# A change to a kernel

A Trainium2 kernel in Tile. Each change is traced through the code before it is run; then its result is given, and at the end why.

## The inputs

From the reference program:

~~~python
D_MODEL = 1024
BATCH = 1
SEQ = 2048
DEPTH = 1
HEAD_DIM = 64
HEADS_PER_GROUP = 8
DILATION_GROUPS = ((128, 1), (512, 4), (2048, 16))
N_GROUPS = len(DILATION_GROUPS)
ATTN_QKV_WIDTH = N_GROUPS * HEADS_PER_GROUP * HEAD_DIM
ATTN_OUT_WIDTH = HEADS_PER_GROUP * HEAD_DIM
BAND_BLOCK = 128
ROPE_THETA = 10000.0
LRU_WIDTH = 1024
LRU_BLOCKS = 16
LRU_BLOCK_WIDTH = LRU_WIDTH // LRU_BLOCKS
CONV_WIDTH = 4
LRU_C = 8.0
N_BRANCHES = 2
SPLIT_SIZES = (ATTN_QKV_WIDTH, ATTN_QKV_WIDTH, ATTN_QKV_WIDTH, ATTN_OUT_WIDTH,
               LRU_WIDTH, LRU_WIDTH, N_BRANCHES * D_MODEL)
IN_WIDTH = sum(SPLIT_SIZES)
SPLIT_POINTS = [int(v) for v in np.cumsum(SPLIT_SIZES)[:-1]]
DEEPNORM_ALPHA = (2.0 * DEPTH) ** 0.25
DEEPNORM_BETA = (8.0 * DEPTH) ** -0.25
LN_EPS = 1e-5
NEG_INF = -1e30
kernel_name = "hybrid_dilated_attn_rglru_deepnorm"
~~~

The reference program's inputs, by name, type and shape:

~~~text
x: float32 [1, 2048, 1024]
w_in: float32 [1, 1024, 9216]
b_in: float32 [1, 9216]
conv_w: float32 [1, 4, 1024]
conv_b: float32 [1, 1024]
lru_wr: float32 [1, 16, 64, 64]
lru_br: float32 [1, 1024]
lru_wi: float32 [1, 16, 64, 64]
lru_bi: float32 [1, 1024]
lru_lambda: float32 [1, 1024]
w_attn_proj: float32 [1, 512, 1024]
w_lru_proj: float32 [1, 1024, 1024]
w_out: float32 [1, 1024, 1024]
b_out: float32 [1, 1024]
ln_gain: float32 [1, 1024]
ln_bias: float32 [1, 1024]
~~~

## The kernel

This version passes the check below. Parts that the changes do not touch are left out, as marked.

~~~python
from contextlib import ExitStack
import concourse.bass as bass
import concourse.tile as tile
from concourse import mybir
from concourse.masks import make_identity
from concourse._compat import with_exitstack
F32 = mybir.dt.float32
F32R = mybir.dt.float32r
AF = mybir.ActivationFunctionType
ALU = mybir.AluOpType
PSUM = bass.MemoryType.PSUM
DRAM = bass.MemoryType.DRAM
P = 128
S = 2048
D = 1024
KT = 8
NCH = 4
CH = 512
HP = 4
NEG = 1e30
ALPHA = 2.0 ** 0.25
EPS = 1e-5
FT_Q, FT_K, FT_V = 0, 12, 24
FT_GA, FT_U, FT_GL, FT_MA, FT_MB = 36, 40, 48, 56, 64
@with_exitstack
def hybrid_block_kernel(ctx: ExitStack, tc: tile.TileContext, a: dict, out: bass.AP):
    nc = tc.nc
    sp, act, dve, pool, pe = nc.sync, nc.scalar, nc.vector, nc.gpsimd, nc.tensor
    def flat(t):
# ... lines 30 to 41 stand in the diff
    wo_scr = [dram.tile([P, D], F32, name=f"wo_scr{k}") for k in range(8)]
    u_scr = [dram.tile([P, CH], F32, name=f"u_scr{i}") for i in range(8)]
    cst = ctx.enter_context(tc.tile_pool(name="cst", bufs=1))
    ident = cst.tile([P, P], F32, name="ident")
    make_identity(nc, ident)
    mask = cst.tile([P, 256], F32, name="mask")
    pool.memset(mask, 0.0)
    pool.affine_select(out=mask[:, 0:P], in_=mask[:, 0:P], pattern=[[1, P]],
                       compare_op=ALU.is_ge, fill=NEG, base=0, channel_multiplier=-1)
    pool.affine_select(out=mask[:, P:256], in_=mask[:, P:256], pattern=[[-1, P]],
                       compare_op=ALU.is_ge, fill=NEG, base=0, channel_multiplier=1)
    b72 = cst.tile([P, 72], F32, name="b72")
    act.dma_start(b72, a["b_in"])
    bh = cst.tile([P, 72], F32, name="bh")
# ... lines 56 to 60 left out
    X = ctx.enter_context(tc.tile_pool(name="X", bufs=1))
    def big(slot, shape, dt, name):
        return (Y if slot[0] == "Y" else Z if slot[0] == "Z" else X).tile(shape, dt, name=name, tag=slot)
    now = {"n": 0}
    late, pe_late = [], []
    def later(lag, fn):
        late.append((now["n"] + lag, fn))
    def pe_later(lag, fn):
        pe_late.append((now["n"] + lag, fn))
    def run(queue):
        due = [x for x in queue if x[0] <= now["n"]]
        queue[:] = [x for x in queue if x[0] > now["n"]]
        for _, fn in due:
            fn()
    E = mybir.EngineType
    ctx.enter_context(tc.manual_schedule(engines={E.PE, E.Activation, E.DVE, E.Pool, E.SP}))
    UNIT = {1: "A11", 2: "A12", 3: "S4", 4: "A22", 5: "S1", 6: "S2", 7: "S3"}
    BLK = {1: "B11", 2: "B21", 3: "B22", 4: "T4", 5: "T1", 6: "T2", 7: "T3"}
# ... lines 79 to 81 left out
    stA = ctx.enter_context(ExitStack())
    sl_p = stA.enter_context(tc.tile_pool(name="sl_p", bufs=1))
    ps = stA.enter_context(tc.tile_pool(name="ps", bufs=2, space=PSUM))
# ... lines 85 to 88 left out
    def take(name, dt=F32R):
        if not vacant:
            raise RuntimeError(f"no slot at {now['n']}: {[x[1].name if hasattr(x[1],'name') else x[1] for x in home.values()]} chains {len(chains)}")
        i = vacant.pop(0)
        t = sl_p.tile([P, CH], dt, tag=f"s{i}", name=name)
        home[id(t)] = (i, t)
        return t
    def give(*ts):
        for t in ts:
            vacant.append(home.pop(id(t))[0])
    def give_sent(*ts):
        for t in ts:
            later(2, lambda t=t: give(t))
    lo_vacant = list(range(NL))
    def take_lo(name):
        i = lo_vacant.pop(0)
        return i, sl_p.tile([P, 2, CH], F32R, tag=f"lo{i}", name=name)
# ... lines 106 to 112 left out
    class Ask:
        def __init__(self, lag=1, need=0, keep=3, cond=None, **eng):
            self.lag, self.need, self.cond, self.eng = lag, need and need + keep, cond, eng
    def spend(**eng):
        for k, v in eng.items():
# ... lines 118 to 121 left out
    def run_chains():
        for ch in list(chains):
            while True:
                t, ask, gen, rank = ch
                if now["n"] < t + ask.lag or len(vacant) < ask.need:
# ... lines 127 to 137 left out
    XB = {}
    xr = {}
    def new_block(n):
        XB[n] = big(XSLOT[n], [P, 4, 2, CH], F32R, f"x{n}") if XSLOT[n] != "XA" else \
            sl_p.tile([P, 4, 2, CH], F32R, tag="XA", name=f"x{n}")
    def hi_lo(n, kk, src, eng=dve):
        t = XB[n][:, kk]
        act.activation(t[:, 0], src, AF.Copy)
        eng.tensor_tensor(out=t[:, 1], in0=src, in1=flat(t[:, 0]), op=ALU.subtract)
# ... lines 147 to 153 left out
        eng.tensor_tensor(out=out, in0=in0, in1=in1, op=op)
# ... lines 155 to 165 left out
    def sums(s):
        def add(n, x, y):
            t = raw[s, n] = take(f"{n}_{s}", F32)
            tt(pool if plan[s][0] and n == "S4" else dve, t, raw[s, x], raw[s, y], ALU.add)
        if plan[s][0]:
            add("S1", "A21", "A22")
            spend(DVE=.9)
        add("S2", "S1", "A11")
        add("S4", "S2", "A12")
# ... lines 175 to 178 left out
    def sum3(s):
        t = raw[s, "S3"] = raw.pop((s, "A21"))
        tt(dve, t, t, raw[s, "A11"], ALU.add)
        spend(DVE=.9)
    def prep_w(s, j):
        n = units_of(s)[j]
        r = raw.pop((s, n))
        h = take(f"h{n}_{s}")
        act.activation(h, r, AF.Copy)
        spend(ACT=.66)
        if (s, j // 2) not in LO:
            LO[s, j // 2] = take_lo(f"l{j}_{s}")
        l = LO[s, j // 2][1][:, j % 2]
        if plan[s][2] is None or not plan[s][0]:
            eng = pool if j % 2 == 0 and s not in (0, 1, len(seq)) else dve
            tt(eng, l, r, flat(h), ALU.subtract)
            if eng is pool:
# ... lines 196 to 200 left out
        if plan[s][2] and not plan[s][0] and (j % 2 or j == 6):
            jj = j - j % 2
            t = LO[s, j // 2][1][:, 0:j - jj + 1]
            later(2, lambda: sp.dma_start(wl_scr[plan[s][3]][:, jj:j + 1], flat(t)))
    def load_lo(s, j):
        t = LO[s, j // 2] = take_lo(f"l{j}_{s}")
        n = 1 if j == 6 else 2
        sp.dma_start(flat(t[1][:, 0:n]), wl_scr[plan[s][3]][:, j:j + n])
    def units_of(s):
        return ("A11", "A12", "A21", "A22") if plan[s][2] is None else [UNIT[p] for p in plan[s][2]]
# ... lines 211 to 213 left out
    def qk_chain(rw, f, c):
# ... lines 215 to 217 left out
        nm = f"{f}_{c}"
        yield Ask(need=1)
        sw = take("sw" + nm)
        for b in range(4):
            sp.dma_start(flat(sw)[32 * b:32 * b + 32], flat(rw)[32 * (b ^ 1):32 * (b ^ 1) + 32])
        yield Ask(lag=2, DVE=1.2 if c < 2 else 1.0, POOL=1.7)
        cos, sin = CS[c % 2]
        tt(dve, flat(rw), flat(rw), cos, ALU.mult)
        tt(pool, flat(sw), flat(sw), sin, ALU.mult)
        yield Ask(lag=1, need=1 if g else 0, DVE=1.2 if g else 1.0)
        if g == 0:
            rp = rw
            tt(dve, flat(rp), flat(rw), flat(sw), ALU.add)
            give(sw)
        else:
            rp = take("rp" + nm)
            v, r = "p (j r) -> p j r", 4 if g == 1 else 16
            tt(dve, blocks(flat(rp), g), flat(rw).rearrange(v, r=r), flat(sw).rearrange(v, r=r), ALU.add)
            give(rw, sw)
        if not isq:
            yield Ask()
            sp.dma_start(qk_scr["k", u][:, c * CH:(c + 1) * CH], flat(rp))
            give_sent(rp)
            return
        yield Ask(need=1, ACT=.66, DVE=.9)
        hi = take("hi" + nm)
        act.activation(hi, flat(rp), AF.Copy, scale=0.125)
        dve.scalar_tensor_tensor(out=rp, in0=flat(rp), scalar=0.125, in1=flat(hi), op0=ALU.mult, op1=ALU.subtract)
        yield Ask()
        for t, part in ((hi, "qh"), (rp, "ql")):
            dst = qk_scr[part, u]
            if g == 2:
                sp.dma_start(dst.rearrange("p (r i) -> p r i", r=16)[:, :, 32 * c:32 * c + 32],
                             flat(t).rearrange("p (r i) -> p r i", r=16))
# ... lines 252 to 261 stand in the diff
        st = {}
        def turn():
            tp = st["tp"] = ps.tile([P, 4, P], F32, tag="t", name=f"vtp{f}_{c}", bufs=2)
            for b in range(4):
                pe.transpose(tp[:, b, :], flat(vt)[:, b * P:(b + 1) * P], ident)
            give(vt)
        yield Ask(cond=lambda: tog["n"] < 2)
        tog["n"] += 1
# ... lines 270 to 279 stand in the diff
        yield Ask()
        sp.dma_start(dst, t)
        give_sent(t)
    def mg_chain(y, sgn, f, c, bank=None):
        i = f - FT_MA
        if bank is None:
            yield Ask(lag=0, ACT=.66)
        act.activation(y, y if bank is None else bank, AF.Tanh, scale=0.5 * sgn, bias=bh[:, f:f + 1])
        if now["n"] >= base[NQ - 1]:
            act.dma_start(mg_scr[i * P:(i + 1) * P, c * CH:(c + 1) * CH], y)
            give(y)
            return
        if base[len(seq) - 2] + 3 <= now["n"] < base[len(seq) + 2]:
            act.dma_start(mg_scr[i * P:(i + 1) * P, c * CH:(c + 1) * CH], y)
# ... lines 294 to 299 left out
    def silu_chain(y, sgn, f, c):
        yield Ask(lag=0, ACT=1.32, need=1)
        t = take(f"si{f}_{c}", F32)
        act.activation(t, y, AF.Tanh, scale=0.5 * sgn, bias=bh[:, f:f + 1])
        act.activation(y, y, AF.Identity, scale=0.5 * sgn, bias=bh[:, f:f + 1])
        yield Ask(DVE=.75)
        dve.scalar_tensor_tensor(out=y, in0=t, scalar=1.0, in1=y, op0=ALU.add, op1=ALU.mult)
        give(t)
        cs = slice(c * CH, (c + 1) * CH)
        if f < FT_U:
            i = f - FT_GA
            yield Ask()
            sp.dma_start(ga_scr[i * P:(i + 1) * P, cs], y)
            give_sent(y)
        else:
# ... lines 315 to 319 left out
            sp.dma_start(hb_scr[i * P:(i + 1) * P, cs], y)
            give_sent(y)
    lrn = cst.tile([P, 4, 8], F32, name="lrn")
    ubs = sl_p.tile([P, 8, 5, 5], F32, name="ubs")
    hst = sl_p.tile([P, 8, 2], F32, name="hst")
    ub_free = [sl_p.tile([P, CH + 4], F32, name=f"ub{j}") for j in range(3)]
    GLG, GW = {}, {}
    begun, gated, done = ({i: 0 for i in range(8)} for _ in range(3))
    gate = {"busy": False, "live": 0}
    put_off = (0, 2, 4, 6)
    def lru(i, c, ub):
        nm = f"{i}_{c}"
        f = FT_U + i
        if c == 1 and i in put_off:
            yield Ask(lag=0, need=1, keep=1, cond=lambda: len(ub_free) > 1)
            ub = ub_free.pop(0)
            sp.dma_start(ub[:, 3:3 + CH], u_scr[i])
        bring_gw = c in ((0, 1) if i in put_off else (0, 2))
        if bring_gw:
            yield Ask(lag=0, need=1, keep=1)
            gr = take("gr" + nm, F32)
            sp.dma_start(gr[:, 0:P], a["wr"][i])
            sp.dma_start(gr[:, P:2 * P], a["wi"][i])
        if c == 1 and i in put_off:
            yield Ask(lag=4)
        yield Ask(lag=0, need=1, keep=6, cond=lambda: gate["live"] < 2 and begun[i] == c, ACT=1.3, DVE=2.7)
        gate["live"] += 1
        begun[i] += 1
        v = take("v" + nm, F32)
        act.activation(ub[:, 0:3], ubs[:, i, c, 0:3], AF.Copy)
        act.activation(v, ub[:, 0:CH], AF.Identity, scale=lrn[:, 0, i:i + 1], bias=lr[:, 4, i:i + 1])
        for j in range(1, 4):
            dve.scalar_tensor_tensor(out=v, in0=ub[:, j:j + CH], scalar=lrn[:, j, i:i + 1], in1=v,
                                     op0=ALU.mult, op1=ALU.add)
        act.activation(ubs[:, i, c + 1, 0:3], ub[:, CH:CH + 3], AF.Copy)
        ub_free.append(ub)
        if bring_gw:
            yield Ask(ACT=.4, DVE=.4, lag=2, need=1, keep=1)
            w = GW[i] = take("gw" + nm)
            act.activation(w[:, 0:2 * P], gr[:, 0:2 * P], AF.Copy)
            tt(dve, w[:, 2 * P:], gr[:, 0:2 * P], flat(w[:, 0:2 * P]), ALU.subtract)
            give(gr)
        yield Ask(lag=0, cond=lambda: gated[i] == c)
# ... lines 363 to 367 left out
        yield Ask(lag=2, cond=lambda: not gate["busy"])
# ... lines 369 to 382 left out
        yield Ask(lag=2, need=3, keep=1, ACT=3.3, DVE=.75)
# ... lines 384 to 387 left out
        act.activation(e, tr, AF.Exp, scale=sp2n[:, i:i + 1], bias=sp2n[:, i:i + 1])
        act.activation(e, e, AF.Identity, scale=0.5, bias=half_t)
        act.activation(tr, tr, AF.Tanh, scale=sp2[:, i:i + 1], bias=sp2[:, i:i + 1])
# ... lines 391 to 400 left out
        act.activation(tr, tr, AF.Identity, bias=one_t)
# ... lines 402 to 434 left out
        for p, (kind, f0, f1) in enumerate(seq):
            plan.append((h, ((f0, kind), (f1, kind)), None if p == 0 else EDGE if p == len(seq) - 1 else FIRST if p == 1 else MID, p, kind))
    NQ = len(plan)
    ticks = [8 if pl[2] is None else 7 for pl in plan]
    base = [sum(ticks[:s]) for s in range(NQ + 1)]
# ... lines 440 to 445 left out
    def result(s, fi, c, bank, u):
        kind = plan[s][4]
        f = plan[s][1][fi][0]
        sgn = -1.0 if fi else 1.0
        nm = f"{f}_{c}"
# ... lines 451 to 478 left out
    def product(s, j):
        order = plan[s][2]
        if order is None:
            fi, k, c = PLAIN[j]
            n, x, first, last, end = f"A{fi + 1}{k + 1}", XB[f"B{k + 1}{c + 1}"], k == 0, k == 1, c == 1
        else:
            n, x, first, last, end = UNIT[order[j]], XB[BLK[order[j]]], True, True, True
# ... lines 486 to 503 left out
    def evacuate(s, j):
        half, _, order, _, _ = plan[s]
        b = Q["b"]
        c0, c1 = 2 * half, 2 * half + 1
# ... lines 508 to 569 left out
    for s, pl in enumerate(plan):
        if pl[0] and pl[4] == "ug":
# ... lines 572 to 574 left out
            at(base[s] - 12, lambda i=i: start_chain(lru(i, 1, None)))
# ... lines 576 to 582 left out
    def comb(kk):
        r11, r12, r22 = (xr["c" + b, kk] for b in ("B11", "B12", "B22"))
        tt(dve, r11, r11, r12, ALU.subtract)
        tt(dve, r12, r22, r12, ALU.subtract)
        tt(dve, r22, r11, r22, ALU.add)
        spend(DVE=2.1)
    def comb4(kk):
        tt(dve, xr["cB21", kk], xr["cB22", kk], xr["cB21", kk], ALU.subtract)
# ... lines 591 to 601 left out
    def bring(t, b, c):
        at(t - 3, lambda: [keep_raw(b, c, kk) for kk in K4])
        at(t, lambda: [one_block(b, kk) for kk in K4])
    E0 = base[len(seq)] - 7
    for t, b, c in ((2, "B11", 2), (3, "B21", 2), (6, "B12", 3), (7, "B22", 3)):
        bring(E0 + t, b, c)
# ... lines 608 to 613 left out
    for f in range(8):
        at(base[len(seq) + 16 + f], lambda f=f: sp.dma_start(wf_scr[f], a["w_f1"][f]))
        at(base[len(seq) + 24 + f], lambda f=f: sp.dma_start(wo_scr[f], a["w_out"][f * P:(f + 1) * P]))
# ... lines 617 to 626 left out
    at(base[len(seq)] - 10, drop_cs)
    at(base[len(seq)] + 12, lambda: load_cs(1))
    HALF = (slice(0, 64), slice(64, P))
    USLOT = (("X3", "X2"), ("X0", "X4"), ("Y0", "X1"))
    VSLOT = {(0, 0): "X5", (2, 0): "Y1", (1, 0): "Y2", (0, 1): "X5", (2, 1): "Y1", (1, 1): "Y2"}
    units = {}
    def unit(u):
        return (0, 2, 1)[u % 3], u // 3
    def unit_parts(u):
        qs, ks = USLOT[u % 3]
        g, hp = unit(u)
        q = {n: qk_scr[n, 4 * g + hp] for n in ("qh", "ql", "k")}
        units[u] = [None, None]
        def k_part(j):
            cols = slice(j * S // 2, (j + 1) * S // 2)
            def split(t):
                K = units[u][1]
                if u == 0:
                    act.activation(K[:, 0, t], flat(K[:, 1, t]), AF.Copy)
                    eng = dve
                else:
                    pool.tensor_copy(K[:, 0, t], flat(K[:, 1, t]))
                    eng = pool
                eng.tensor_tensor(out=K[:, 1, t], in0=flat(K[:, 1, t]), in1=flat(K[:, 0, t]), op=ALU.subtract)
            def fn():
                if j == 0:
                    units[u][1] = big(ks, [P, 2, S], F32R, f"B{u}")
# ... lines 654 to 660 stand in the diff
                if i == 0:
                    units[u][0] = big(qs, [P, 2, S], F32R, f"A{u}")
                sp.dma_start(flat(units[u][0][:, i]), q[n])
            return fn
        return [k_part(0), k_part(1), q_part(0, "qh"), q_part(1, "ql")]
    VT = {}
    def v_parts(g, j):
        src = v_scr[g][j]
# ... lines 669 to 675 stand in the diff
                elif g == 1:
                    sp.dma_start(V[:, 4 * i:4 * i + 4], src[i * CH:(i + 1) * CH].rearrange("(j r) f -> j r f", r=4))
                else:
                    sp.dma_start(V[:, 4 * i:4 * i + 4], src.rearrange("(i r) f -> i r f", r=16)[:, 4 * i:4 * i + 4])
            return fn
        return [part(i) for i in range(4)]
    def scales():
        lam = lr[:, 7, :]
        yield Ask(lag=1, DVE=.4)
        t = [cst.tile([P, 8], F32, name=f"spt{i}") for i in range(4)]
        dve.tensor_scalar(out=t[0], in0=lam, scalar1=-1.0, scalar2=None, op0=ALU.mult)
        dve.tensor_tensor(out=t[1], in0=lam, in1=t[0], op=ALU.min)
        act.activation(t[1], t[1], AF.Exp)
        yield Ask(lag=1, DVE=.4)
        dve.tensor_scalar(out=t[2], in0=t[1], scalar1=2.0, scalar2=None, op0=ALU.add)
        yield Ask(lag=1, DVE=.8)
        dve.reciprocal(out=t[2], in_=t[2])
        dve.tensor_tensor(out=t[1], in0=t[1], in1=t[2], op=ALU.mult)
        dve.tensor_tensor(out=t[2], in0=t[1], in1=t[1], op=ALU.mult)
        dve.tensor_scalar(out=t[3], in0=t[2], scalar1=1.0 / 17, scalar2=1.0 / 15, op0=ALU.mult, op1=ALU.add)
        for c in (13, 11, 9, 7, 5, 3, 1):
            yield Ask(lag=1, DVE=.4)
            dve.tensor_tensor(out=t[3], in0=t[3], in1=t[2], op=ALU.mult)
            dve.tensor_scalar(out=t[3], in0=t[3], scalar1=1.0 / c, scalar2=None, op0=ALU.add)
        dve.tensor_tensor(out=t[3], in0=t[3], in1=t[1], op=ALU.mult)
        dve.tensor_scalar(out=t[0], in0=t[0], scalar1=0.0, scalar2=2.0, op0=ALU.max, op1=ALU.mult)
        dve.scalar_tensor_tensor(out=sp2, in0=t[3], scalar=4.0, in1=t[0], op0=ALU.mult, op1=ALU.add)
# ... lines 703 to 748 left out
    first, second, third, firstv = unit_parts(0), unit_parts(1), unit_parts(2), v_parts(0, 0)
    low = NS
    where = [(s, j) for s in range(NQ) for j in range(ticks[s])]
    for T, (s, j) in enumerate(where):
# ... lines 753 to 758 left out
        for fn in events.pop(T, []):
# ... lines 760 to 762 left out
        if s == NQ - 1:
            for fn in ((), first[:2], first[2:], second[:2], firstv, second[2:], ())[j]:
# ... lines 765 to 777 left out
        n += 1
        assert n < len(where) + 60, (len(chains), late, pe_late)
    now["n"] = n
    assert not events, events
    stA.close()
    stB = ctx.enter_context(ExitStack())
    at_p = stB.enter_context(tc.tile_pool(name="at_p", bufs=2, reuse_waits="tile"))
    Y = stB.enter_context(tc.tile_pool(name="Y", bufs=1, reuse_waits="tile"))
    aps = stB.enter_context(tc.tile_pool(name="aps", bufs=2, space=PSUM, reuse_waits="tile"))
    def prev(g, n):
        if g == 0:
            return n - 1 if n >= 1 else None
        if g == 1:
# ... lines 791 to 870 stand in the diff
        if scale is None:
            act.activation(h, r, AF.Copy)
            eng.tensor_tensor(out=l, in0=r, in1=flat(h), op=ALU.subtract)
        else:
            act.activation(h, r, AF.Copy, scale=scale)
            dve.scalar_tensor_tensor(out=l, in0=r, scalar=scale, in1=flat(h), op0=ALU.mult, op1=ALU.subtract)
    def prep_wl(f, lag):
        if f % 2 == 0:
            WL["t"] = big(("X2", "X5", "X0", "X1")[f // 2], [P, 2, 2, 8, P], F32R, f"wl{f}")
        t = WL[f] = WL["t"][:, f % 2]
        for j in range(2):
            ks = slice(4 * j, 4 * j + 4)
            sp.dma_start(flat(t[:, 1, ks]), wf_scr[f][:, 4 + 4 * j:8 + 4 * j])
            later(lag, lambda ks=ks: split(t[:, 0, ks], t[:, 1, ks], 0.5))
    def load_h(c, k, lag):
        if k % 4 == 0:
# ... lines 887 to 919 stand in the diff
    for f in range(4, 8):
        prep_wl(f, f - 3)
    stB.close()
    Z = ctx.enter_context(tc.tile_pool(name="Z", bufs=1, reuse_waits="tile"))
# ... lines 924 to 979 stand in the diff
        t = WA[f] = WA["t"][:, f % 4]
        sp.dma_start(flat(t[:, 1]), wf_scr[f][:, 0:4])
        later(lag, lambda: split(t[:, 0], t[:, 1], 0.5))
    def load_wo(k):
        if k % 2 == 0:
            WO["t"] = big(("Z2", "X5", "X0", "X1")[k // 2], [P, 2, 2, D], F32R, f"wo{k}")
        WO[k] = WO["t"][:, k % 2]
        for j in range(2):
            cs = slice(j * CH, (j + 1) * CH)
            sp.dma_start(flat(WO[k][:, 1, cs]), wo_scr[k][:, cs])
    def split_wo(k, j):
        cs = slice(j * CH, (j + 1) * CH)
        split(WO[k][:, 0, cs], WO[k][:, 1, cs])
    def load_at(c, k, lag):
        if k == 0:
            AT[c] = big("X2", [P, 4, 2, CH], F32R, f"at{c}")
# ... lines 996 to 1002 stand in the diff
        c, f = divmod(n, 8)
        GB[n] = gt(f"gB{n}")
        sp.dma_start(GB[n], mg_scr[D + f * P:D + (f + 1) * P, c * CH:(c + 1) * CH])
    def yb_job(n):
        c, f = divmod(n, 8)
        cs = slice(c * CH, (c + 1) * CH)
        run(late)
        if n + 2 < 32:
            load_gb(n + 2)
        yb = fp.tile([P, CH], F32, tag="y", name=f"yb{c}{f}", bufs=4)
        for k in range(8):
            xx = HH[c, k]
            pe.matmul(yb, WL[f][:, 0, k], xx[:, 0], start=(k == 0), stop=False)
# ... lines 1016 to 1019 left out
        gb = GB.pop(n)
        dve.scalar_tensor_tensor(out=gb, in0=gb, scalar=1.0, in1=yb, op0=ALU.add, op1=ALU.mult)
        later(1, lambda: sp.dma_start(yb_scr[f * P:(f + 1) * P, cs], gb))
        now["n"] += 1
    YG = {}
    def load_ya(i):
        c, f = divmod(i, 8)
        cs = slice(c * CH, (c + 1) * CH)
        YG[i] = gt(f"gA{i}"), rc_p.tile([P, CH], F32, tag="rc", name=f"ybr{i}")
        sp.dma_start(YG[i][0], mg_scr[f * P:(f + 1) * P, cs])
        sp.dma_start(YG[i][1], yb_scr[f * P:(f + 1) * P, cs])
    load_gb(0)
    load_gb(1)
    for n in range(32):
        c, f = divmod(n, 8)
        if c + 1 < NCH:
            for k in range(2 * f, 2 * f + 2) if f < 4 else ():
                load_h(c + 1, k, min(k + 2, 7) - f)
        elif f < 4:
            for k in range(2 * f, 2 * f + 2):
                prep_wa(k, k + 2 - f if k < 6 else 4)
        if n in (12, 14, 28, 29, 30, 31):
            load_wo({12: 0, 14: 1, 28: 2, 29: 3, 30: 4, 31: 5}[n])
        if n == 26:
            for k in range(4):
                load_at(0, k, k + 2)
        for k in range(1 if 16 <= n < 20 else 2 if n >= 30 else 0):
            later(0, lambda q=wo.pop(0): split_wo(*q))
        yb_job(n)
        if n >= 30:
# ... lines 1050 to 1055 stand in the diff
    for _ in range(5):
        run(late)
        run(pe_late)
        now["n"] += 1
    run(late)
    stC.close()
    vx_p = ctx.enter_context(tc.tile_pool(name="vx_p", bufs=1, reuse_waits="tile"))
    vec = []
    def load_vec(j):
        vec.append(vx_p.tile([P, D], F32, name=f"vec{j}"))
        sp.dma_start(vec[j], a["vecs"][j:j + 1, :].broadcast_to([P, D]))
    epst = cst.tile([P, 1], F32, name="epst")
    dve.memset(epst, EPS)
    ME, XR, MS = {}, {}, {}
    def ya_job(i):
        c, f = divmod(i, 8)
        if i + 3 < 32:
            load_ya(i + 3)
        ga, yb = YG.pop(i)
        ya = fp.tile([P, CH], F32, tag="y", name=f"ya{c}{f}", bufs=4)
# ... lines 1076 to 1080 left out
        if f == 0:
            ME[c] = big(("Z0", "Z1")[c % 2], [P, 8, CH], F32, f"me{c}")
        dve.scalar_tensor_tensor(out=ga, in0=ga, scalar=1.0, in1=ya, op0=ALU.add, op1=ALU.mult)
        pool.tensor_tensor(out=ME[c][:, f], in0=ga, in1=yb, op=ALU.add)
    def load_xr(tt):
        XR[tt] = vx_p.tile([P, D], F32, tag="x", name=f"x{tt}", bufs=3)
        sp.dma_start(XR[tt], a["x"][tt * P:(tt + 1) * P, :])
    def split_m(tt, ks=slice(0, 8)):
        c, b = divmod(tt, 4)
        m = ME[c][:, ks, b * P:(b + 1) * P]
        if ks.start == 0:
            MS[tt] = tuple(vx_p.tile([P, 8, P], F32R, tag=t, name=f"{t}{tt}", bufs=2) for t in ("mh", "ml"))
        mh, ml = (t[:, ks] for t in MS[tt])
        act.activation(mh, m, AF.Copy)
        dve.tensor_tensor(out=ml, in0=m, in1=flat(mh), op=ALU.subtract)
    def out_job(tt):
        rows = slice(tt * P, (tt + 1) * P)
        x = XR.pop(tt)
        dve.scalar_tensor_tensor(out=x, in0=x, scalar=ALPHA, in1=vec[0], op0=ALU.mult, op1=ALU.add)
        mh, ml = MS.pop(tt)
        last = tt == 15
        parts = [slice(0, CH), slice(CH, CH + 256), slice(CH + 256, D)] if last else [slice(0, CH), slice(CH, D)]
        zz = [fp.tile([P, CH], F32, tag="z", name=f"z{tt}{n}", bufs=3)[:, 0:hs.stop - hs.start] for n, hs in enumerate(parts)]
        for k0, k1 in ((0, 6), (6, 8)) if tt == 0 else ((0, 8),) if tt % 4 else ((0, 7), (7, 8)):
            for z, hs in zip(zz, parts):
                for k in range(k0, k1):
                    w = WO[k]
                    pe.matmul(z, mh[:, k], w[:, 0, hs], start=(k == 0), stop=False)
                    pe.matmul(z, mh[:, k], w[:, 1, hs], start=False, stop=False)
                    pe.matmul(z, ml[:, k], w[:, 0, hs], start=False, stop=(k == 7))
        if tt + 1 < 16:
            load_xr(tt + 1)
            split_m(tt + 1, slice(0, 8 if (tt + 1) % 4 else 7))
        st_ = cst.tile([P, 4, 6], F32, tag="st", name=f"st{tt}", bufs=2)
        n = 0
        for z, hs in zip(zz, parts):
            dve.tensor_tensor(out=x[:, hs], in0=x[:, hs], in1=z, op=ALU.add)
            step = 256 if last else CH
            for q in range(hs.start, hs.stop, step):
                dve.bn_stats(out=st_[:, n, :], in_=x[:, q:q + step])
                n += 1
        mv = cst.tile([P, 4], F32, tag="mv", name=f"mv{tt}", bufs=2)
        dve.bn_aggr(out=mv[:, 0:2], in_=st_[:, 0:n])
        act.activation(mv[:, 2:3], mv[:, 1:2], AF.Sqrt, bias=epst)
        halves = (slice(0, CH), slice(CH, D))
        def centre(hs):
            dve.scalar_tensor_tensor(out=x[:, hs], in0=x[:, hs], scalar=mv[:, 0:1], in1=vec[1][:, hs],
                                     op0=ALU.subtract, op1=ALU.mult)
        centre(halves[0])
        dve.reciprocal(out=mv[:, 2:3], in_=mv[:, 2:3])
        dve.tensor_scalar(out=mv[:, 1:2], in0=mv[:, 1:2], scalar1=EPS, scalar2=-0.5, op0=ALU.add, op1=ALU.mult)
        dve.tensor_tensor(out=mv[:, 3:4], in0=mv[:, 2:3], in1=mv[:, 2:3], op=ALU.mult)
        dve.tensor_scalar(out=mv[:, 3:4], in0=mv[:, 3:4], scalar1=mv[:, 1:2], scalar2=1.5, op0=ALU.mult, op1=ALU.add)
        dve.tensor_tensor(out=mv[:, 2:3], in0=mv[:, 2:3], in1=mv[:, 3:4], op=ALU.mult)
        for hs, eng in zip(halves, (sp, act) if last else (act, act)):
            if hs.start:
                centre(hs)
            dve.scalar_tensor_tensor(out=x[:, hs], in0=x[:, hs], scalar=mv[:, 2:3], in1=vec[2][:, hs],
                                     op0=ALU.mult, op1=ALU.add)
# ... lines 1140 to 1204 left out
def kernel(**inputs):
# ... lines 1206 to 1211 left out
    arrays, aps = {}, {}
    for name, v in lay.items():
        arrays[f"in_{name}_dram"] = v
        aps[name] = nc.dram_tensor(f"in_{name}_dram", v.shape, _mybir.dt.from_np(v.dtype), kind="ExternalInput").ap()
# ... lines 1216 to 1220 left out
~~~

## The check

Each version is built for the chip and then run in the instruction-level simulator with its race detector on. The run must end, and the outputs must be finite and agree with the reference within bounds. A version can fail by a data race, a semaphore race, a deadlock, NaN or inf, wrong values, a read of memory that it has not written, or a refusal by the build. The simulator fills memory that was never written with NaN and refuses most reads of bytes that still belong to an earlier tile. Tile gives a tile its slot at its first write; tiles of one tag take their slots in the order in which the code first writes them, while other ready work may be reordered; a deadlock over slots is found when the kernel is built.

## Change 1, to the kernel above

~~~diff
--- before.py
+++ after.py
@@ -30,12 +30,13 @@
         return t.bitcast(F32)
     dram = ctx.enter_context(tc.tile_pool(name="dram", bufs=1, space=DRAM))
     ga_scr = dram.tile([4 * P, S], F32, name="ga_scr")
-    o_scr = [[dram.tile([S, 132], F32, name=f"o_scr{g}{hp}") for hp in range(HP)] for g in range(3)]
+    o_scr = [[dram.tile([P, S], F32, name=f"o_scr{g}{hp}") for hp in range(HP)] for g in range(3)]
+    st_scr = dram.tile([S, 48], F32, name="st_scr")
     at_scr = dram.tile([4 * P, S], F32, name="at_scr")
     hb_scr = dram.tile([D, S], F32, name="hb_scr")
     mg_scr = dram.tile([2 * D, S], F32, name="mg_scr")
     yb_scr = dram.tile([D, S], F32, name="yb_scr")
-    v_scr = [[dram.tile([S, 260], F32, name=f"v_scr{g}{j}") for j in range(2)] for g in range(3)]
+    v_scr = [[dram.tile([S, 256], F32, name=f"v_scr{g}{j}") for j in range(2)] for g in range(3)]
     qk_scr = {(n, u): dram.tile([P, S], F32, name=f"{n}_scr{u}") for u in range(12) for n in ("qh", "ql", "k")}
     wl_scr = [dram.tile([P, 7, CH], F32, name=f"wl_scr{p}") for p in range(36)]
     wf_scr = [dram.tile([P, 12, P], F32, name=f"wf_scr{f}") for f in range(8)]
@@ -252,10 +253,7 @@
             else:
                 sp.dma_start(dst[:, c * CH:(c + 1) * CH], flat(t))
         give_sent(hi, rp)
-    vs_free = [sl_p.tile([P, 4, 130], F32, name=f"vs{j}") for j in range(2)]
-    for t in vs_free:
-        dve.memset(t[:, :, 0:1], 1.0)
-        dve.memset(t[:, :, 129:130], 1.0)
+    vs_free = [sl_p.tile([P, 4, P], F32, name=f"vs{j}") for j in range(2)]
     tog = {"n": 0}
     def v_chain(vt, sgn, f, c):
         g, hp = divmod(f - FT_V, 4)
@@ -270,10 +268,10 @@
         pe_later(2, turn)
         yield Ask(lag=3, cond=lambda: len(vs_free) > 0, ACT=.66)
         vs = vs_free.pop(0)
-        act.activation(vs[:, :, 1:129], st["tp"], AF.Copy, scale=sgn)
+        act.activation(vs, st["tp"], AF.Copy, scale=sgn)
         tog["n"] -= 1
         yield Ask()
-        dst = v_scr[g][hp // 2][c * CH:(c + 1) * CH, (hp % 2) * 130:(hp % 2) * 130 + 130]
+        dst = v_scr[g][hp // 2][c * CH:(c + 1) * CH, (hp % 2) * P:(hp % 2) * P + P]
         sp.dma_start(dst.rearrange("(b p) f -> p b f", p=P), vs)
         vs_free.append(vs)
     def store_chain(t, dst):
@@ -654,7 +652,7 @@
                 sp.dma_start(flat(units[u][1][:, 1, cols]), q["k"][:, cols])
                 for i in range(2):
                     c0 = (2 * j + i) * CH
-                    later(3 + i, lambda c0=c0: split(slice(c0, c0 + CH)))
+                    later(3 + i if u < 2 else 1, lambda c0=c0: split(slice(c0, c0 + CH)))
             return fn
         def q_part(i, n):
             def fn():
@@ -669,7 +667,7 @@
         def part(i):
             def fn():
                 if i == 0:
-                    VT[g, j] = big(VSLOT[g, j], [P, 16, 260], F32, f"V{g}{j}")
+                    VT[g, j] = big(VSLOT[g, j], [P, 16, 256], F32, f"V{g}{j}")
                 V = VT[g, j]
                 if g == 0:
                     sp.dma_start(V[:, 4 * i:4 * i + 4], src[i * CH:(i + 1) * CH].rearrange("(n p) f -> p n f", p=P))
@@ -791,80 +789,103 @@
             return n - 4 if n >= 4 else None
         return None
     st = {}
-    def step_s(m):
-        u, n = divmod(m, 16)
+    sta, ot = {}, {}
+    def first(i, j):
+        u, q = divmod(i, 4)
+        g, _ = unit(u)
+        return 0 if prev(g, 4 * q + j) is not None else P
+    def scores(i):
+        u, q = divmod(i, 4)
         g, _ = unit(u)
         A, B = units[u]
-        pv = prev(g, n)
-        lo = 0 if pv is not None else P
-        s = [aps.tile([P, CH], F32, tag="s", name=f"s{m}{h}", bufs=4) for h in range(2)]
-        if n % 4 == 0:
-            st["osb"] = at_p.tile([P, 4, 132], F32, tag="osb", name=f"osb{m}", bufs=6)
-        osb = st["osb"]
-        for i, (x, y) in enumerate(((0, 0), (1, 0), (0, 1))):
-            for h, hs in enumerate(HALF):
-                q, K = A[hs, x, n * P:(n + 1) * P], B[hs, y]
-                if g == 2:
-                    k = K.rearrange("p (c r i) -> p r c i", c=4, r=16)[:, max(n - 1, 0):n + 1]
-                elif pv is None:
-                    k = K[:, n * P:(n + 1) * P]
-                elif g == 0:
-                    k = K[:, (n - 1) * P:(n + 1) * P]
-                else:
-                    c, r = divmod(n, 4)
-                    k = K[:, (c - 1) * CH:(c + 1) * CH].rearrange("p (c r j) -> p r c j", c=2, r=4)[:, r]
-                pe.matmul(s[h][:, (0 if g == 2 and n else lo):256], q, k, start=(i == 0), stop=(i == 2))
-        p = at_p.tile([P, 2, 256], F32, tag="p", name=f"p{m}", bufs=5)
+        if q == 0:
+            sta[u] = at_p.tile([P, 16, 4], F32, tag="sta", name=f"sta{u}", bufs=3)
+            ot[u] = at_p.tile([P, S], F32, tag="ot", name=f"ot{u}")
+        for w in range(2):
+            s = st["s", i, w] = [aps.tile([P, 2, 256], F32, tag="s", name=f"s{i}{w}{h}", bufs=4) for h in range(2)]
+            for j in range(2):
+                n = 4 * q + 2 * w + j
+                lo = first(i, 2 * w + j)
+                for x, y in ((0, 0), (1, 0), (0, 1)):
+                    for h, hs in enumerate(HALF):
+                        K = B[hs, y]
+                        if g == 2:
+                            k = K.rearrange("p (i r) -> p r i", r=16)[:, n]
+                        elif lo:
+                            k = K[:, n * P:(n + 1) * P]
+                        elif g == 0:
+                            k = K[:, (n - 1) * P:(n + 1) * P]
+                        else:
+                            c, r = divmod(n, 4)
+                            k = K[:, (c - 1) * CH:(c + 1) * CH].rearrange("p (c r j) -> p r c j", c=2, r=4)[:, r]
+                        pe.matmul(s[h][:, j, lo:256], A[hs, x, n * P:(n + 1) * P], k, start=(x + y == 0), stop=(y == 1))
+    def peak(i, j, h):
+        u, q = divmod(i, 4)
+        lo = first(i, j)
+        if h == 0:
+            st["p", i, j] = at_p.tile([P, 2, 256], F32, tag="p", name=f"p{i}{j}", bufs=8)
+        dve.tensor_tensor_reduce(out=st["p", i, j][:, h, lo:256], in0=st["s", i, j // 2][h][:, j % 2, lo:256],
+                                 in1=mask[:, lo:256], scale=1.0, scalar=3e38, op0=ALU.add, op1=ALU.min,
+                                 accum_out=sta[u][:, 4 * q + j, h:h + 1])
+    def expo(i, j, h):
+        u, q = divmod(i, 4)
+        p = st["p", i, j][:, h, first(i, j):256]
+        s = sta[u][:, 4 * q + j]
+        act.activation(p, p, AF.Exp, scale=-1.0, bias=s[:, h:h + 1], accum_out=s[:, 2 + h:3 + h])
+    def turn(i, j):
+        p = st.pop(("p", i, j))
+        pt = st["t", i, j] = aps.tile([P, 4, P], F32, tag="t", name=f"pt{i}{j}", bufs=3)
         for h in range(2):
-            mm = osb[:, n % 4, 130 + h:131 + h]
-            dve.tensor_tensor_reduce(out=p[:, h, lo:256], in0=s[h][:, lo:256], in1=mask[:, lo:256],
-                                     scale=1.0, scalar=3e38, op0=ALU.add, op1=ALU.min, accum_out=mm)
-            act.activation(p[:, h, lo:256], p[:, h, lo:256], AF.Exp, scale=-1.0, bias=mm)
-        st["p", m] = (p, lo, osb)
-    def step_t(m):
-        p, lo, osb = st["p", m]
-        pt = aps.tile([P, 4, P], F32, tag="t", name=f"pt{m}", bufs=2)
-        ptb = at_p.tile([P, 4, P], F32, tag="pt", name=f"ptb{m}", bufs=3)
-        for h in range(2):
-            for x in range(lo // P, 2):
+            for x in range(first(i, j) // P, 2):
                 pe.transpose(pt[:, 2 * h + x, :], p[:, h, x * P:(x + 1) * P], ident)
-        dst, src = ptb, pt
-        if lo:
-            dst, src = (t.rearrange("p (h x) f -> p h x f", x=2)[:, :, 1, :] for t in (ptb, pt))
-        if m % 3 == 1 or m % 3 and not 176 <= m < 187:
+    def bring(i, j, eng):
+        dst, src = at_p.tile([P, 4, P], F32, tag="pt", name=f"ptb{i}{j}", bufs=5), st["t", i, j]
+        st["t", i, j] = dst
+        if first(i, j):
+            dst, src = (t.rearrange("p (h x) f -> p h x f", x=2)[:, :, 1, :] for t in (dst, src))
+        if eng is act:
             act.activation(dst, src, AF.Copy)
         else:
             dve.tensor_copy(dst, src)
-        st["t", m] = ptb
-    def step_v(m):
-        u, n = divmod(m, 16)
+    def values(i):
+        u, q = divmod(i, 4)
         g, hp = unit(u)
         V = VT[g, hp // 2]
-        vo = 130 * (hp % 2)
-        p, lo, osb = st.pop(("p", m))
-        ptb = st.pop(("t", m))
-        if n % 2 == 0:
-            st["o"] = aps.tile([P, 2, 130], F32, tag="o", name=f"o{m}", bufs=2)
-        o = st["o"]
-        pv = prev(g, n)
-        for h in range(2):
-            for x in range(lo // P, 2):
-                kb = n if x else pv
-                pe.matmul(o[:, n % 2, h * 65:h * 65 + 65], ptb[:, 2 * h + x, :], V[:, kb, vo + h * 65:vo + h * 65 + 65],
-                          start=(x == lo // P), stop=(x == 1))
-        if n % 2:
-            b = n % 4 - 1
-            dve.tensor_copy(osb[:, b:b + 2, 0:130], o)
-        if n % 4 == 3:
-            dst = o_scr[g][hp]
+        o = st["o", i] = aps.tile([P, 4, P], F32, tag="o", name=f"o{i}", bufs=1)
+        for j in range(4):
+            ptb = st.pop(("t", i, j))
+            n = 4 * q + j
+            for x in range(first(i, j) // P, 2):
+                for h, hs in enumerate(HALF):
+                    v0 = P * (hp % 2) + 64 * h
+                    pe.matmul(o[hs, j, :], V[:, n if x else prev(g, n), v0:v0 + 64], ptb[:, 2 * h + x, :],
+                              start=(x == first(i, j) // P), stop=(x == 1))
+    def leave(i):
+        u, q = divmod(i, 4)
+        g, hp = unit(u)
+        o, t = st.pop(("o", i)), ot[u]
+        cs = slice(q * CH, (q + 1) * CH)
+        if g == 0:
+            dve.tensor_copy(t[:, cs].rearrange("p (b q) -> p b q", b=4), o)
+        elif g == 1:
+            dve.tensor_copy(t[:, cs].rearrange("p (j r) -> p j r", r=4), o.rearrange("p r j -> p j r"))
+        else:
+            dve.tensor_copy(t.rearrange("p (j r) -> p j r", r=16)[:, :, 4 * q:4 * q + 4], o.rearrange("p r j -> p j r"))
+        if g < 2:
+            later(1, lambda: sp.dma_start(o_scr[g][hp][:, cs], t[:, cs]))
+        elif q == 3:
+            later(1, lambda: sp.dma_start(o_scr[g][hp], t))
+        if q == 3:
+            f0 = 4 * (3 * hp + g)
+            dst = st_scr[:, f0:f0 + 4]
             if g == 0:
-                dst = dst[(n - 3) * P:(n + 1) * P].rearrange("(b q) f -> q b f", b=4)
-            elif g == 1:
-                c = n // 4
-                dst = dst[c * CH:(c + 1) * CH].rearrange("(q r) f -> q r f", r=4)
+                later(1, lambda: sp.dma_start(dst.rearrange("(n q) f -> q n f", q=P), sta[u]))
+            elif g == 2:
+                later(1, lambda: sp.dma_start(dst.rearrange("(q n) f -> q n f", q=P), sta[u]))
             else:
-                dst = dst.rearrange("(q r) f -> q r f", r=16)[:, n - 3:n + 1]
-            later(2, lambda: act.dma_start(dst, osb))
+                for c in range(4):
+                    later(1, lambda c=c: sp.dma_start(dst[c * CH:(c + 1) * CH].rearrange("(q r) f -> q r f", r=4),
+                                                      sta[u][:, 4 * c:4 * c + 4]))
     WL, WA, WO, HH, AT = {}, {}, {}, {}, {}
     def split(h, l, scale=None, eng=dve):
         r = flat(l)
@@ -887,33 +908,73 @@
             HH["t"] = big((("X3", "X4"), ("Z0", "Z1"))[c % 2][k // 4], [P, 4, 2, CH], F32R, f"h{c}{k}")
         t = HH[c, k] = HH["t"][:, k % 4]
         sp.dma_start(flat(t[:, 1]), hb_scr[k * P:(k + 1) * P, c * CH:(c + 1) * CH])
-        later(lag, lambda: split(t[:, 0], t[:, 1], eng=dve if c else pool))
-    NB = 12 * 16
+        def parts():
+            if c:
+                split(t[:, 0], t[:, 1])
+            else:
+                pool.tensor_copy(t[:, 0], flat(t[:, 1]))
+                pool.tensor_tensor(out=t[:, 1], in0=flat(t[:, 1]), in1=flat(t[:, 0]), op=ALU.subtract)
+        later(lag, parts)
+    NG = 48
     for fn in v_parts(2, 0) + third:
         fn()
-    VORD = {0: (1, 0), 4: (0, 1), 5: (2, 1), 6: (1, 1)}
+    VORD = {1: (1, 0), 16: (0, 1), 20: (2, 1), 24: (1, 1)}
     loads = []
-    for m in range(NB + 4):
-        u, n = divmod(m, 16)
+    for i in range(NG + 2):
+        u = i // 4
+        on, off = i < NG, 0 < i <= NG
         run(late)
-        if m < NB:
-            step_s(m)
-        if 3 <= m < NB + 3:
-            step_t(m - 3)
-        if m >= 4:
-            step_v(m - 4)
-        if n == 1 and 1 <= u <= 9:
+        if i in VORD:
+            loads += v_parts(*VORD[i])
+        if i % 4 == 0 and 1 <= u <= 9:
             loads += unit_parts(u + 2)
-        if n == 7 and u in VORD:
-            loads += v_parts(*VORD[u])
-        if loads:
-            loads.pop(0)()
-        if u == 11 and n in (1, 2):
-            prep_wl(n - 1, 4)
-        if u == 11 and 3 <= n < 11:
-            load_h(0, n - 3, 4)
-        if u == 11 and n in (11, 12):
-            prep_wl(n - 9, 9)
+        for _ in range(2):
+            if loads:
+                loads.pop(0)()
+        if on:
+            scores(i)
+        if i > 1:
+            leave(i - 2)
+        if off:
+            expo(i - 1, 3, 0)
+            expo(i - 1, 3, 1)
+        if on:
+            peak(i, 0, 0)
+            peak(i, 0, 1)
+            expo(i, 0, 0)
+            peak(i, 1, 0)
+        if off:
+            turn(i - 1, 0)
+            bring(i - 1, 0, act)
+            turn(i - 1, 1)
+            bring(i - 1, 1, dve)
+        if on:
+            expo(i, 0, 1)
+            peak(i, 1, 1)
+            peak(i, 2, 0)
+        if off:
+            turn(i - 1, 2)
+            bring(i - 1, 2, act)
+        if on:
+            expo(i, 1, 0)
+        if off:
+            turn(i - 1, 3)
+            bring(i - 1, 3, act if i % 2 and u % 3 != 1 else dve)
+            values(i - 1)
+        if on:
+            peak(i, 2, 1)
+            peak(i, 3, 0)
+            peak(i, 3, 1)
+            expo(i, 1, 1)
+            expo(i, 2, 0)
+            expo(i, 2, 1)
+        if i in (41, 42):
+            prep_wl(i - 41, 4)
+        if 44 <= i < 48:
+            load_h(0, 2 * (i - 44), 1)
+            load_h(0, 2 * (i - 44) + 1, 1)
+        if i in (46, 47):
+            prep_wl(i - 44, 4)
         now["n"] += 1
     now["n"] += 9
     run(late)
@@ -924,56 +985,67 @@
     rc_p = ctx.enter_context(tc.tile_pool(name="rc_p", bufs=4, reuse_waits="tile"))
     fp = ctx.enter_context(tc.tile_pool(name="fp", bufs=2, space=PSUM, reuse_waits="tile"))
     stC = ctx.enter_context(ExitStack())
-    cb_p = stC.enter_context(tc.tile_pool(name="cb_p", bufs=3, reuse_waits="tile"))
+    cb_p = stC.enter_context(tc.tile_pool(name="cb_p", bufs=2, reuse_waits="tile"))
+    wt_p = stC.enter_context(tc.tile_pool(name="wt_p", bufs=1, reuse_waits="tile"))
     def gt(name):
         return rc_p.tile([P, CH], F32, tag="gt", name=name)
+    W = {}
+    def load_stats():
+        W["s"] = wt_p.tile([P, 16, 48], F32, name="stats")
+        sp.dma_start(W["s"], st_scr.rearrange("(b p) f -> p b f", p=P))
+        sel = W["sel"] = wt_p.tile([P, 12, 2, 64], F32R, name="sel")
+        pool.memset(flat(sel), 1.0)
+        for sgn in (1, -1):
+            pool.affine_select(out=sel, in_=flat(sel), pattern=[[-4 * sgn, 12], [-2 * sgn, 2], [0, 64]],
+                               compare_op=ALU.is_ge, fill=0.0, base=0 if sgn > 0 else 1, channel_multiplier=sgn)
+    def weigh():
+        v = W["s"].rearrange("p b (k g f) -> p (b k) g f", g=3, f=4)
+        w = wt_p.tile([P, 64, 3, 2], F32, name="wgt")
+        M = wt_p.tile([P, 64, 2], F32, name="wmx")
+        hl = W["hl"] = wt_p.tile([P, 928], F32R, name="whl")
+        m = [v[:, :, g, 0:2] for g in range(3)]
+        dve.memset(flat(hl[:, 768:]), 0.0)
+        dve.tensor_tensor(out=M, in0=m[0], in1=m[1], op=ALU.min)
+        dve.tensor_tensor(out=M, in0=M, in1=m[2], op=ALU.min)
+        for g in range(3):
+            dve.tensor_tensor(out=w[:, :, g], in0=M, in1=m[g], op=ALU.subtract)
+        act.activation(w, w, AF.Exp)
+        def norm():
+            for g in range(3):
+                dve.tensor_tensor(out=v[:, :, g, 0:2], in0=w[:, :, g], in1=v[:, :, g, 2:4], op=ALU.mult)
+            dve.tensor_tensor(out=M, in0=m[0], in1=m[1], op=ALU.add)
+            dve.tensor_tensor(out=M, in0=M, in1=m[2], op=ALU.add)
+            dve.reciprocal(out=M, in_=M)
+            for g in range(3):
+                dve.tensor_tensor(out=w[:, :, g], in0=w[:, :, g], in1=M, op=ALU.mult)
+            p = hl[:, 0:768].rearrange("p (k g h e) -> p k g h e", g=3, h=2, e=2)
+            act.activation(p[..., 0], w, AF.Copy)
+            dve.tensor_tensor(out=p[..., 1], in0=w, in1=flat(p[..., 0]), op=ALU.subtract)
+        later(1, norm)
+    def spread(c):
+        tp = fp.tile([P, 4, P], F32, tag="ct", name=f"wtp{c}", bufs=1)
+        for b in range(4):
+            k = 48 * (4 * c + b)
+            pe.transpose(tp[:, b, :], flat(W["hl"][:, k:k + P]), ident)
+        wt = W[c] = wt_p.tile([P, CH], F32R, tag="wT", name=f"wT{c}", bufs=2)
+        act.activation(wt.rearrange("p (b q) -> p b q", b=4), tp, AF.Copy)
     def combine(c, hp):
         cs = slice(c * CH, (c + 1) * CH)
         nm = f"{c}{hp}"
-        oc = cb_p.tile([P, 3, 4, 132], F32, tag="oc", name="oc" + nm)
+        oc = cb_p.tile([P, 4, CH], F32, tag="oc", name="oc" + nm)
         for g in range(3):
-            sp.dma_start(oc[:, g], o_scr[g][hp][cs].rearrange("(j r) f -> j r f", r=4))
-        mm = oc[:, :, :, 130:132]
-        ov = [oc[:, g, :, 1:129] for g in range(3)]
-        M = cb_p.tile([P, 4, 2], F32, tag="cM", name="cM" + nm)
-        E_ = cb_p.tile([P, 3, 4, 2], F32, tag="cE", name="cE" + nm)
-        L = cb_p.tile([P, 3, 4, 2], F32, tag="cL", name="cL" + nm)
-        cg = {}
-        def weights():
-            dve.tensor_tensor(out=M, in0=mm[:, 0], in1=mm[:, 1], op=ALU.min)
-            dve.tensor_tensor(out=M, in0=M, in1=mm[:, 2], op=ALU.min)
+            sp.dma_start(oc[:, g], o_scr[g][hp][:, cs])
+        sp.dma_start(oc[:, 3], ga_scr[hp * P:(hp + 1) * P, cs])
+        def mix():
             for g in range(3):
-                dve.tensor_tensor(out=E_[:, g], in0=M, in1=mm[:, g], op=ALU.subtract)
-            act.activation(E_, E_, AF.Exp)
-        def norm():
-            ga = cb_p.tile([P, CH], F32, tag="ga", name="ga" + nm)
-            sp.dma_start(ga, ga_scr[hp * P:(hp + 1) * P, cs])
-            cg["ga"] = ga
-            for g in range(3):
-                dve.tensor_tensor(out=L[:, g, :, 0:1], in0=E_[:, g, :, 0:1], in1=oc[:, g, :, 0:1], op=ALU.mult)
-                dve.tensor_tensor(out=L[:, g, :, 1:2], in0=E_[:, g, :, 1:2], in1=oc[:, g, :, 129:130], op=ALU.mult)
-            dve.tensor_tensor(out=M, in0=L[:, 0], in1=L[:, 1], op=ALU.add)
-            dve.tensor_tensor(out=M, in0=M, in1=L[:, 2], op=ALU.add)
-            dve.reciprocal(out=M, in_=M)
-            for g in range(3):
-                dve.tensor_tensor(out=E_[:, g], in0=E_[:, g], in1=M, op=ALU.mult)
-                o = ov[g].rearrange("p r (e d) -> p r e d", e=2)
-                pool.tensor_tensor(out=o, in0=o, in1=E_[:, g].unsqueeze(3).broadcast_to([P, 4, 2, 64]), op=ALU.mult)
-            pool.tensor_tensor(out=ov[0], in0=ov[0], in1=ov[1], op=ALU.add)
-            pool.tensor_tensor(out=ov[0], in0=ov[0], in1=ov[2], op=ALU.add)
-        def turn():
-            tp = fp.tile([P, 4, P], F32, tag="ct", name="ctp" + nm, bufs=1)
-            for r in range(4):
-                pe.transpose(tp[:, r, :], oc[:, 0, r, 1:129], ident)
-            def gate():
-                ga = cg["ga"]
-                gv = ga.rearrange("p (j r) -> p r j", r=4)
-                dve.tensor_tensor(out=gv, in0=gv, in1=tp, op=ALU.mult)
-                later(1, lambda: sp.dma_start(at_scr[hp * P:(hp + 1) * P, cs], ga))
-            gate()
-        later(1, weights)
-        later(2, norm)
-        pe_later(4, turn)
+                bc = fp.tile([P, CH], F32, tag="z", name=f"bc{nm}{g}", bufs=3)
+                pe.matmul(bc, W["sel"][:, 3 * hp + g].rearrange("p h d -> p (h d)"), W[c], start=True, stop=True)
+                dve.tensor_tensor(out=oc[:, g], in0=oc[:, g], in1=bc, op=ALU.mult)
+            for g in (1, 2):
+                pool.tensor_tensor(out=oc[:, 0], in0=oc[:, 0], in1=oc[:, g], op=ALU.add)
+            pool.tensor_tensor(out=oc[:, 3], in0=oc[:, 0], in1=oc[:, 3], op=ALU.mult)
+            later(1, lambda: sp.dma_start(at_scr[hp * P:(hp + 1) * P, cs], oc[:, 3]))
+        pe_later(2, mix)
     def prep_wa(f, lag):
         if f % 4 == 0:
             WA["t"] = big(("X3", "X4")[f // 4], [P, 4, 2, 4, P], F32R, f"wa{f}")
@@ -996,7 +1068,7 @@
         t = AT[c]
         sp.dma_start(flat(t[:, k, 1]), at_scr[k * P:(k + 1) * P, c * CH:(c + 1) * CH])
         later(lag, lambda: split(t[:, k, 0], t[:, k, 1]))
-    cmb = {3 + (3 * i) // 2: divmod(i, 4) for i in range(16)}
+    cmb = {4 + (4 * i) // 3: divmod(i, 4) for i in range(16)}
     wo = [(k, j) for k in range(4) for j in range(2)] + [(4, 0), (5, 0), (4, 1), (5, 1), (6, 0), (7, 0), (6, 1), (7, 1)]
     GB = {}
     def load_gb(n):
@@ -1050,6 +1122,12 @@
             load_ya(n - 30)
         if n in cmb:
             combine(*cmb[n])
+            if cmb[n][1] == 0:
+                pe_later(1, lambda c=cmb[n][0]: spread(c))
+        if n == 0:
+            load_stats()
+        if n == 1:
+            weigh()
     load_wo(6)
     load_wo(7)
     load_ya(2)
~~~

### Trace

Step 1, the hunks in order.
- Scratch: `o_scr` becomes `[P, S]`, `st_scr` `[S, 48]` is new, `v_scr` shrinks to 256 columns.
- `vs_free`: the ones columns and their memsets go; tiles are `[P, 4, P]`.
- `v_chain`: the copy fills all of `vs`; the store uses 128-column halves.
- `k_part`: the split lag becomes 1 for u of 2 and above.
- `v_parts`: `V` is `[P, 16, 256]`.
- Attention loop: groups of four blocks; tags s, t, o, p, pt, ot, sta; new key indexing for g == 2.
- `load_h`: chunk 0 splits wholly on pool. New load timings.
- Combine: `weigh`, `spread`, selector matmuls, tags z and ct; `cmb` is renumbered.

Step 2, V without ones. `act.activation(vs, st["tp"], ...)` writes every column that the DMA sends, 128 per hp, and 2 × 128 = 256 is the tile width. `values` reads `v0 = P * (hp % 2) + 64 * h`, at most 192, to 256. The sums formerly taken from the ones columns now come from `accum_out=s[:, 2 + h:3 + h]` in `expo`. All four `sta` columns are written for each n before `leave` stores them.

Step 3, PSUM in the loop. Banks: s 4, t 3, o 1, eight in all. Each s tile is `[P, 2, 256]` fp32, one bank; the two halves h, which are different row tiles, write different banks. In a bank, j = 0 finishes its three matmuls before j = 1 starts, so the second start clears only bits that are no longer needed. In `o`, h = 0 writes partitions 0-63 and h = 1 writes 64-127. The Trainium skill's PSUM page makes the zero region bank × quadrant, so the two open groups do not clear each other. With `lo` = 128, columns 0:128 stay unwritten, but `peak`, `expo` and `turn` all begin at `first(i, j)`.

Step 4, slot lifetimes. At trip i, `peak` opens p tiles for i while i-1 still holds up to four: eight at most, and bufs=8. `values(i-1)` needs o with bufs=1, and `leave(i-2)` stands earlier in the same trip. Trip 16: `v_parts(0, 1)` targets X5 while `values(15)`, later in the trip, still reads `VT[0, 0]`. Can that close a cycle? SP waits for PE. The keys of unit 4 that `scores(16)` needs were loaded from trip 8, and `ot[3]` needs only the stores of `ot[1]`, issued about trip 9. PE therefore does not depend on the waiting DMA. Trips 20 and 24 have the same shape. V(0,1) arrives over trips 16-17 and is read at trip 25.

Step 5, split lag. `unit_parts(u + 2)` enters at trip 4u; two loads run per trip, so with four V parts ahead they run at trips 18-19 for u = 4. The splits run a trip later, before trip 24. Unit 2 loads before the loop and is used at trip 8.

Step 6, keys for g == 2. The changed line is `k = K.rearrange("p (i r) -> p r i", r=16)[:, n]`. Which layout does K hold? `qk_chain` stores each chunk with `sp.dma_start(qk_scr["k", u][:, c * CH:(c + 1) * CH], flat(rp))`. `rp` was written through `blocks(flat(rp), g)`; that helper's body is left out, but the q path views the same kind of tile as `flat(t).rearrange("p (r i) -> p r i", r=16)`, residue-major in the chunk. The removed reader, which passes, used `"p (c r i) -> p r c i", c=4, r=16`. So K is chunk, residue, then 32 positions.
Does anything reorder it on the way? `k_part` loads `q["k"][:, cols]` into the same columns, and `split` keeps the positions. No hunk changes either. Keys of residue n therefore lie at 512c + 32n + i.
By hand, n = 0: the right columns are 0-31, 512-543, 1024-1055, 1536-1567. The new view takes 0, 16, 32, 48, ... Column 16 holds residue 0, position 16; column 32 holds residue 1, position 0; column 48 holds residue 1, position 16. n = 15: the view takes 15, 31, 47, ...; the right columns begin at 480. All sixteen residues get mixed.
Queries are stored as `"p (r i) -> p r i"` with 32c offsets, so `A[hs, x, n * P:(n + 1) * P]` is one residue. `V[:, n]` comes from `"(i r) f -> i r f"`, also one residue in order of i. Scores are thus formed against foreign keys, and the causal mask pairs them with unrelated positions. The probabilities then weight V of residue n. Shapes agree: 128 columns into `lo:256`, stride 16 elements, in bounds, all split. Nothing refuses it and every value is finite.

Step 7, extent. `unit(u)` gives g = 2 for u = 1, 4, 7, 10, so all heads are hit in one of three groups. Statistics and outputs are both wrong, and `weigh` mixes them into nearly every output row.

Step 8, combine. `st_scr` rows: g = 0 n·128 + q; g = 1 c·512 + 4q + r; g = 2 16q + n; all are token order. `hl` has 48 columns per row block; `spread` reaches 48·15 + 128 = 848, under 928, and the tail 768: is zeroed. `sel` is one where p is 4k + 2h or the next, matching `(k g h e)` with k = 3hp + g. Rows past 47 meet zeros. `norm` runs a trip after `weigh`; `spread` first runs after trip 4. Banks y 4, z 3, ct 1 make eight. The last combine is at 4 + 60 // 3 = 24; `load_at(0, ...)` at 26 reads chunk 0, stored long before.

Step 9, late loads. `load_h` at trip 44 takes X3, last read by unit 9's scores, then X4 at trip 46, last read at trip 43. `prep_wl` at 41 takes X2, and at 46 X5, last used by unit 9. All are past their readers.

Step 10, space. `at_p` and the combine pools grow by several KiB; the totals need lines that are left out, so no sum is formed.

Step 11, weighing. The only fault found is step 6, certain on every schedule and silent in build and race detector. The error spans a third of the attention groups, while the kernel keeps hi/lo splits for accuracy, so bounds that absorb it are unlikely. The forecast is finite outputs that disagree with the reference; a space refusal is a remote alternative.

Verdict before the run: it gives wrong values (chance of passing: 4 in 100).

### Result

The version deadlocked.

~~~text
DeadlockException: Deadlock detected!
Tile oc02_19142 (needed by I-19143, InstDMACopy from kernel.py::1037) is waiting for a slot of tag 'oc' of pool 'cb_p' (bufs=2); all of that tag's slots are held by oc00_19063, oc01_19099.
Tile bc030_19353 (needed by I-19354, InstMatmult from kernel.py::1042) is waiting for a slot of tag 'z' of pool 'fp' (bufs=3); all of that tag's slots are held by bc020_19263, bc021_19266, bc022_19269.
If the tiles on a line above must be live at the same time, raise bufs= for their tag or give some of them another tag.
  line 1295, in kernel: with _tile.TileContext(nc) as tc:
~~~

## Trying a fix

Tag 'oc' has two slots, held by oc00 and oc01 when oc02 loads. Combines stand at trips 4, 5, 6, 8; `pe_later(2, mix)` runs three trips after each (likely in `yb_job`'s left-out lines), the `at_scr` store one later. SP thus meets oc02's load at trip 6 before oc00's releasing store at trip 8, and waits for itself. The bc030 line follows: bc020 to bc022 wait for oc02's data. The change's `cb_p` count and renumbered `cmb` set it off. A repair must put each release before the third load. A third slot costs 8 KiB resting on left-out totals; combines two apart spaced by three trips, with `mix` and `spread` one trip sooner, keep two. Step 6's key view, a separate fault behind this one, is mended too.

~~~diff
--- before.py
+++ after.py
@@ -811,5 +811,5 @@
                         K = B[hs, y]
                         if g == 2:
-                            k = K.rearrange("p (i r) -> p r i", r=16)[:, n]
+                            k = K.rearrange("p (c r i) -> p r c i", c=4, r=16)[:, n]
                         elif lo:
                             k = K[:, n * P:(n + 1) * P]
@@ -1046,5 +1046,5 @@
             pool.tensor_tensor(out=oc[:, 3], in0=oc[:, 0], in1=oc[:, 3], op=ALU.mult)
             later(1, lambda: sp.dma_start(at_scr[hp * P:(hp + 1) * P, cs], oc[:, 3]))
-        pe_later(2, mix)
+        pe_later(1, mix)
     def prep_wa(f, lag):
         if f % 4 == 0:
@@ -1069,5 +1069,5 @@
         sp.dma_start(flat(t[:, k, 1]), at_scr[k * P:(k + 1) * P, c * CH:(c + 1) * CH])
         later(lag, lambda: split(t[:, k, 0], t[:, k, 1]))
-    cmb = {4 + (4 * i) // 3: divmod(i, 4) for i in range(16)}
+    cmb = {4 + (3 * i) // 2: divmod(i, 4) for i in range(16)}
     wo = [(k, j) for k in range(4) for j in range(2)] + [(4, 0), (5, 0), (4, 1), (5, 1), (6, 0), (7, 0), (6, 1), (7, 1)]
     GB = {}
@@ -1124,5 +1124,5 @@
             combine(*cmb[n])
             if cmb[n][1] == 0:
-                pe_later(1, lambda c=cmb[n][0]: spread(c))
+                pe_later(0, lambda c=cmb[n][0]: spread(c))
         if n == 0:
             load_stats()
~~~

Combines move to trips 4, 5, 7, 8, ..., 26. A combine at n mixes at n + 2 and stores at the start of n + 3, before the combine two later loads. `spread` runs at n + 1, after `norm` and before its first `mix`. The last store comes at trip 29; no space is added. The key view again selects one residue per block. The placement of `run(pe_late)` and parts of the combine never yet simulated remain the risk. Chance of passing: 84 in 100.

The patched version passed the check.

The run confirms that the new order builds and agrees with the reference; the patched version was not run on a chip. The patch cures the cycle, giving up one trip between load and `mix`; the last combine moves from 24 to 26. "renumbered `cmb` set it off" gives the renumbering too much: the old `3 + (3 * i) // 2` also falls short with two slots at lag 2. "A repair must put each release before the third load" is too strict: with a third slot the fourth load is the one that counts, and a store on another engine's queue would not stand behind SP's load. Neither was run. No run tested the key hunk alone.

## Why change 1 failed

On an engine that keeps the written order, the load that reuses a slot must be written after the store that frees it. `E.SP` in `manual_schedule` fixes SP's order. Here the store comes no sooner than four trips after its `combine`, while `combine` i+2 comes two or three after i. If `yb_job`'s left-out lines run `pe_late`, the patch makes both three, with the store at the start of the trip and the load at its end. Before the change, three slots and a PE transpose as last reader kept SP out of such a wait.

On a chip. The build stops while the instructions are being ordered, so no program exists and nothing reaches a chip.

The trace in hindsight. Step 8 stopped short at "Banks y 4, z 3, ct 1 make eight. The last combine is at 4 + 60 // 3 = 24". Those numbers hold, but it never ran trips 4, 5 and 6 against `cb_p` with `bufs=2`. Step 4 counted slots for the attention loop only.

The earlier kernel's SP store read `ga`, another tile; the change made it read `oc[:, 3]`.

Step 8 also says `norm` runs a trip after `weigh`. It is registered at the end of trip 1 with lag 1, so it runs in trip 3.

Step 6's key-layout fault agrees with the printed stores and with the old reader. The patched version does not have it: `"p (c r i) -> p r c i"` returns. Step 11 forecast finite outputs from it, but the deadlock in the build comes first.

To carry over. When a change cuts a tag's `bufs`, brings its loads forward or delays its last use, list the tag's loads and last uses in the written order. If the engine that loads the tag keeps that order and also issues the use that frees a slot, that use must be written before the load that reuses the slot.
